# A change to a kernel

A Trainium2 kernel in raw Bass. Each change is traced through the code before it is run; then its result is given, and at the end why.

## The inputs

From the reference program:

~~~python
D_MODEL = 1024
BATCH = 1
SEQ = 512
DEPTH = 2
N_MIXERS = 2
N_GDN_LAYERS = (DEPTH + N_MIXERS - 1) // N_MIXERS
N_MLA_LAYERS = DEPTH // N_MIXERS
GDN_HEADS = 8
GDN_HEAD_DIM = 128
GDN_KEY_DIM = GDN_HEADS * GDN_HEAD_DIM
GDN_VALUE_DIM = GDN_HEADS * GDN_HEAD_DIM
GDN_CONV = 4
GDN_CHUNK = 64
GDN_IN = 2 * GDN_KEY_DIM + 2 * GDN_VALUE_DIM + 2 * GDN_HEADS
MLA_HEADS = 8
MLA_NOPE = 128
MLA_ROPE = 64
MLA_V = 128
MLA_Q_RANK = 384
MLA_KV_RANK = 256
MLA_IN = MLA_Q_RANK + MLA_KV_RANK + MLA_ROPE
ROPE_THETA = 10000.0
Q_BLOCK = 128
D_FF = ((8 * D_MODEL + 3 * 256 - 1) // (3 * 256)) * 256
N_MOD = 6
EPS = 1e-6
CHUNK = 64
MEM_LEN = 256
NEG_INF = -1e30
A_Q_HEADS = 8
A_KV_HEADS = 2
A_HEAD_DIM = 64
A_WINDOW = 128
A_WIN_CHUNKS = A_WINDOW // CHUNK
A_WIDTH = A_Q_HEADS * A_HEAD_DIM
B_HEADS = 4
B_KEY_DIM = 128
B_VAL_DIM = 128
B_WIDTH = B_HEADS * B_VAL_DIM
ROT_BASE = 10000.0
C_WIDTH = D_MODEL
C_CONV = 3
X_HEADS = 4
X_HEAD_DIM = D_MODEL // X_HEADS
ODD_IN = 4 * C_WIDTH
def setup_inputs(seed=0):
    out = dict(first_inputs(seed))
    for name, value in second_inputs(seed + 1).items():
        if name != "x":
            out[name + "_2"] = value
    return out
def setup_inputs(seed=0):
    import zlib
    import numpy as np
    out = dict(_drawn_inputs(seed))
    spreads = {}
    factors = {'gdn_norm_g': 3.212,
     'mla_q_norm_g': 8.0,
     'mla_kv_norm_g': 6.393,
     'e_norm_2': 5.453,
     'e_sink_2': 64.0,
     'o_norm_2': 17.451,
     'o_conv_b_2': 64.0,
     'c_norm_2': 8.0,
     'c_mem_norm_2': 8.0,
     'final_norm_2': 29.912}
    for name, (base, spread) in spreads.items():
        noise = np.random.default_rng([zlib.crc32(name.encode()), seed]).standard_normal(out[name].shape)
        drawn = base * np.exp(spread * noise) if base else spread * noise
        out[name] = __import__('jax').numpy.asarray(drawn.astype(out[name].dtype))
    for name, factor in factors.items():
        out[name] = (out[name] * factor).astype(out[name].dtype)
    return out
~~~

## The kernel

This version passes the check below. Parts that the changes do not touch are left out, as marked.

~~~python
from contextlib import ExitStack, contextmanager
import numpy as np
import concourse.bass as bass
from concourse import mybir
ALU = mybir.AluOpType
ACT = mybir.ActivationFunctionType
AX_X = mybir.AxisListType.X
F32 = mybir.dt.float32
F32R = mybir.dt.float32r
I32 = mybir.dt.int32
P = 128
T = 512
TT = T // P
D = 1024
KD = D // P
# ... lines 16 to 18 left out
MEM = 256
# ... lines 20 to 27 left out
def tables():
# ... lines 29 to 50 left out
    ang = (inv[:, None] * np.arange(T, dtype=f)[None, :]).astype(f).astype(np.float64)
# ... lines 52 to 61 left out
    cols = np.stack([np.tile(inv_rope, 4),
                     np.tile(np.repeat(np.array([1.0, -1.0], f), 32), 2)], 1).astype(f)
    return square, wide, cols
VEC_A = [("ada_b0", 48), ("ada_b1", 48), ("c", 8), ("conv_w0", 8), ("conv_w1", 8), ("conv_w2", 8)]
VEC_B = [("mix0", 8), ("mix1", 8), ("ffn0", 8), ("ffn1", 8), ("gdn_norm", 1), ("q_norm", 3),
# ... lines 67 to 74 left out
SLAB0, USE0 = {}, {}
_s = _u = 0
for _name, _n in PLAN:
    SLAB0[_name], USE0[_name] = _s, _u
    _s += _n
    _u += {"ab": 0, "mla": 24}.get(_name, _n)
NORM_OF = {"mix0": 0, "ffn0": 1, "mix1": 2, "ffn1": 3, "e": 4, "x0": 5, "o": 6, "x1": 7}
# ... lines 82 to 88 stand in the diff
ADA_HEAD = 8
ADA_LAYER = 6 * D // ADA_COLS
class Own:
    def __init__(self, eng, sem):
        self.eng, self.sem, self.base, self.off, self.n = eng, sem, 0, 0, 0
    def __call__(self, ins):
        ins.then_inc(self.sem, 1)
        self.n += 1
        return self.n
    def settle(self, n=None):
        self.eng.wait_ge(self.sem, self.off + self.base + (self.n if n is None else n))
# ... lines 100 to 107 stand in the diff
        self.base, self.off, self.n = outer + per * count, 0, 0
def build(nc, a, out):
    ctx = ExitStack()
    with ctx:
        def sb(name, shape, dt=F32):
            return ctx.enter_context(nc.sbuf_tensor(name, shape, dt))
        def sem(name):
            return ctx.enter_context(nc.semaphore(name))
        xT = sb("xT", [P, KD, T])
        hH, hL = sb("hH", [P, KD, T], F32R), sb("hL", [P, KD, T], F32R)
# ... lines 118 to 125 left out
        WIDE = sb("WIDE", [P, 8, T])
        adaw = [WIDE[:, 4 * n:4 * n + 4].rearrange("p a (b t) -> p (a b) t", t=ADA_COLS) for n in range(2)]
        adaacc = sb("adaacc", [P, 2, ADA_COLS])
        A = sb("A", [P, 18, T])
# ... lines 130 to 139 left out
        at, col = 0, {}
        for group, base in ((VEC_A, 0), (VEC_B, P)):
            at = base
# ... lines 143 to 146 left out
        modT = sb("modT", [P, 2 * 48])
        gainA = sb("gainA", [P, 4, KD])
        zeros8, ones8 = sb("zeros8", [P, KD]), sb("ones8", [P, KD])
# ... lines 150 to 152 left out
        bc8 = sb("bc8", [P, 3, 8])
        cw = sb("cw", [P, 24, 4])
# ... lines 155 to 158 left out
        S = sb("S", [P, 2, P])
# ... lines 160 to 162 left out
        banks = [ctx.enter_context(nc.psum_tensor(f"bank{n}", [P, T], F32)) for n in range(8)]
        acc, SS, B3, B4, B5, B6, B7 = banks[:2], banks[2], *banks[3:]
        rstd, tn = B6, (B4, B5)
        w_loaded = [sem(f"w_loaded{n}") for n in range(2)]
        w_begun = sem("w_begun")
        w_high = sem("w_high")
        w_split = sem("w_split")
        slab_done = sem("slab_done")
# ... lines 171 to 177 stand in the diff
        rstd_ready, t_ready, hh_ready, h_ready = sem("rstd_ready"), sem("t_ready"), sem("hh_ready"), sem("h_ready")
        yt_ready, yh_ready, y_ready = sem("yt_ready"), sem("yh_ready"), sem("y_ready")
        mod_ready = sem("mod_ready")
        sc_ready, nm_ready, exp_done, pn_ready = sem("sc_ready"), sem("nm_ready"), sem("exp_done"), sem("pn_ready")
        tr_ready, pt_ready, pv_done = sem("tr_ready"), sem("pt_ready"), sem("pv_done")
        sil_ready, u_ready, vec_ready, f_norm = sem("sil_ready"), sem("u_ready"), sem("vec_ready"), sem("f_norm")
        r_vt, r_qk, r_vtok, r_sc, r_scm, r_pv, r_osq, r_oss, r_ors = (
            sem(f"r_{n}") for n in ("vt", "qk", "vtok", "sc", "scm", "pv", "osq", "oss", "ors"))
        x_memt, x_memp, x_memhi, x_vp, x_vtok, x_pv = (sem(f"x_{n}") for n in ("memt", "memp", "memhi", "vp", "vtok", "pv"))
        out_done = sem("out_done")
        g = {n: sem("g_" + n) for n in (
# ... lines 189 to 191 left out
        m = {n: sem("m_" + n) for n in (
# ... lines 193 to 199 left out
        def _(sp):
            def load(s, slot, src, kc, cols=P):
                if not isinstance(s, int) or s >= 2:
                    sp.wait_ge(w_split, s - 1)
                sp.dma_start(slab_view(stage[slot], kc, cols), src).then_inc(w_loaded[slot], 16)
            def load_ada(n, slot, layer, at):
                if not isinstance(n, int) or n >= 2:
                    sp.wait_ge(ada_summed, n - 1)
                src = a["ada_w"][layer].rearrange("(k p) (n c) -> n p k c", p=P, c=ADA_COLS)
                sp.dma_start(adaw[slot], src[at]).then_inc(ada_loaded[slot], 16)
# ... lines 210 to 214 left out
            def ffn_loads(f):
                for half in range(2):
# ... lines 217 to 220 left out
                    def turn(i, ada):
                        load(s0 + i * 2, 0, gate[i + HALF * half], KD)
                        load(s0 + i * 2 + 1, 1, up[i + HALF * half], KD)
                        if ada:
                            for j in range(2):
                                n = 12 * half + i * 2 + j
                                load_ada(ADA_LAYER + n, j, 1, n)
                    if f == 0:
                        with sp.Fori(0, 6) as i:
                            turn(i, True)
                        with sp.Fori(6, HALF) as i:
                            turn(i, False)
                    else:
                        with sp.Fori(0, HALF) as i:
                            turn(i, False)
# ... lines 236 to 269 stand in the diff
                for j in range(4):
                    load(SLAB0["gdn"] + i * 4 + j, j % 2, vin[i + 8 * j], KD)
            def head_ada(i):
                for j in range(2):
                    load_ada(ADA_HEAD + i * 2 + j, j, 0, ADA_HEAD + i * 2 + j)
            head_slabs(0)
            with sp.Fori(0, 7) as i:
# ... lines 277 to 320 left out
        def _(pool):
# ... lines 322 to 339 left out
        def _(pe):
            pe.sem_inc(tr_ready, 2)
            pe.sem_inc(pv_done, 2)
            def free(b, uses):
                pe.wait_ge(taken[b], uses + 1)
# ... lines 345 to 352 left out
            def slab(s, slot, uses, xh, xl, kc=KD, n=T):
                pe.wait_ge(w_split, s + 1)
                free(slot, uses)
                product(acc[slot], slot, xh, xl, kc, n).then_inc(slab_done, 1)
            def first_pair(which, s, uses):
# ... lines 358 to 360 left out
                for k in range(KD):
                    pe.wait_ge(h_ready, KD * NORM_OF[which] + k + 1)
                    for j in range(2):
                        h, l = slab_view(wH[j], KD)[:, k, :], slab_view(wL[j], KD)[:, k, :]
                        pe.matmul(acc[j][:], h, hH[:, k, :], start=k == 0, stop=False)
                        pe.matmul(acc[j][:], h, hL[:, k, :], start=False, stop=False)
                        mm = pe.matmul(acc[j][:], l, hH[:, k, :], start=False, stop=k == KD - 1)
                        if k == KD - 1:
                            mm.then_inc(slab_done, 1)
            def turn_over(bank, tiles, width=P):
# ... lines 371 to 380 stand in the diff
                pe.wait_ge(sq_ready, 9 * r + 1)
                pe.matmul(SS[:], ones, sq[:, 1, :], start=True, stop=False).then_inc(ss_done, 1)
            def squares(slot, count, last=False):
                pe.wait_ge(sq_ready, count)
                pe.matmul(SS[:], ones, sq[:, slot, :], start=False, stop=last).then_inc(ss_done, 1)
            def norm_squares(r):
                squares_first(r)
                squares(1, 9 * r + 1)
                for k in range(KD):
                    squares(k % 2, 9 * r + k + 2, k == KD - 1)
# ... lines 391 to 401 left out
            def ffn(f, r):
                for half in range(2):
                    name = f"f{f}{half}up"
                    s0, u0 = SLAB0[name], USE0[name]
                    def turn(i, ada, first=False):
                        if first:
                            first_pair(f"ffn{f}", s0, u0 // 2)
                        else:
                            for j in range(2):
                                slab(s0 + i * 2 + j, j, u0 // 2 + i, hH, hL)
                        if ada:
                            for j in range(2):
                                ada_group(ADA_LAYER + 12 * half + i * 2 + j, j)
# ... lines 415 to 417 left out
                    if f == 0:
                        with pe.Fori(peeled, 6) as i:
                            turn(i, True)
                        with pe.Fori(6, HALF) as i:
                            turn(i, False)
                    else:
                        with pe.Fori(peeled, HALF) as i:
                            turn(i, False)
# ... lines 426 to 432 stand in the diff
            pe.wait_ge(x_in, 16)
            xtok = A[:, 0:8].rearrange("p (t a) c -> p t (a c)", t=TT)
            for k in range(KD):
# ... lines 436 to 444 stand in the diff
                for k in range(KD):
                    h, l = slab_view(wH[k // 4], 4, 16)[:, k % 4], slab_view(wL[k // 4], 4, 16)[:, k % 4]
                    o, c = B3[:, 16 * t:16 * t + 16], slice(t * P, (t + 1) * P)
                    pe.matmul(o, hH[:, k, c], h, start=k == 0, stop=False)
                    pe.matmul(o, hL[:, k, c], h, start=False, stop=False)
                    mm = pe.matmul(o, hH[:, k, c], l, start=False, stop=k == KD - 1)
            mm.then_inc(slab_done, 2)
# ... lines 452 to 454 left out
            pe.matmul(B4[:, 32:64], table("chunk_of"), gflat, start=True, stop=True).then_inc(g["gsum"], 1)
            q, k_, v, gs, E, dec, attn, LT, X, XT, ktok, wT, Pm, vn = (A[:, n] for n in range(14))
            def head_sums(i, chunks):
                for c in chunks:
# ... lines 459 to 466 left out
                    if k == KD - 1:
                        mm.then_inc(slab_done, 1)
            def head_squares(i):
                for j, bank in enumerate((B3, B4)):
                    pe.wait_ge(g["sq"], i * 2 + j + 1)
                    pe.matmul(bank[:], ones, sq[:, j, :], start=True, stop=True).then_inc(g["ss"], 1)
            def head(i, ahead):
# ... lines 474 to 486 stand in the diff
                        c = slice(t * P, (t + 1) * P)
                        mm = pe.matmul(bank[:, c], k_[:, c], rhs[:, c], start=True, stop=True)
                    mm.then_inc(g["gram"], 1)
                pe.wait_ge(g["erow"], i + 1)
                turn_over(B6, [vraw[:, t * P:(t + 1) * P] for t in range(TT)])
                turn_over(B7, [k_[:, t * P:(t + 1) * P] for t in range(TT)]).then_inc(g["wtok"], 1)
                fill(7, 9)
                pe.wait_ge(g["xt"], i * LEVELS + 1)
                turn_over(B5, [XT[:, t * P:(t + 1) * P] for t in range(TT)]).then_inc(g["xp"], 1)
# ... lines 496 to 694 left out
            def cross(r):
                base = UNIT0[f"x{r}"]
# ... lines 697 to 700 left out
                def turn(i):
                    s0, u0 = SLAB0[f"x{r}"] + i * 6, USE0[f"x{r}"] // 2 + i * 3
                    for j in range(2):
                        slab(s0 + j, j, u0, memH, memL, n=MEM)
                    for j in range(2):
                        slab(s0 + 2 + j, j, u0 + 1, memH, memL, n=MEM)
                    if isinstance(i, int):
                        first_pair(f"x{r}", s0 + 4, u0 + 2)
                    else:
                        for j in range(2):
                            slab(s0 + 4 + j, j, u0 + 2, hH, hL)
                    free(0, u0 + 3)
                    free(1, u0 + 3)
                    for t in range(2):
                        for c in range(2):
                            mm = pe.transpose(B7[:, t * MEM + c * P:t * MEM + (c + 1) * P], vtx[:, c, t * P:(t + 1) * P], ident)
                    mm.then_inc(x_vp, 1)
                    def score(u, bank):
                        for c in range(2):
                            mm = pe.matmul(bank[:, 0:MEM], qx[:, c, u * P:(u + 1) * P], kx[:, c, :], start=c == 0, stop=c == 1)
                        return mm
                    def pv(u):
                        if u < TT - 1:
                            return
                        pe.wait_ge(x_vtok, r * 4 + i + 1)
                        for c in range(2):
                            pe.wait_ge(y_ready, 24 + 16 * r + i * 2 + c - 1)
                            for b in range(2):
                                mm = pe.matmul((SS, B7)[c][:], vx[:, b, c * P:(c + 1) * P], ptx[:, b, :], start=b == 0, stop=b == 1)
                            mm.then_inc(x_pv, 1)
                    attend(base + i * TT, TT, score, [2] * TT, pv)
# ... lines 732 to 750 left out
            for k in range(KD):
# ... lines 752 to 754 left out
                turn_over((B4, B5)[k % 2], [A[:, k, t * P:(t + 1) * P] for t in range(TT)]).then_inc(turned, 1)
        @block.scalar
        def _(act):
# ... lines 758 to 760 left out
            def inv_sqrt(ready, count, out, in_, mean, times=1.0, load=True):
                if load:
                    act.preload_act_table_set(LN_EXP)
                act.wait_ge(ready, count)
# ... lines 765 to 767 left out
            def square_x(k, slot, r, count):
                act.wait_ge(ss_done, 10 * r + count + 1)
                act.activation(sq[:, slot, :], xT[:, k, :], ACT.Square).then_inc(sq_ready, 1)
            def squares_of_x(r, before):
                for k in range(KD):
                    act.wait_ge(x_ready, before + k + 1)
# ... lines 774 to 782 stand in the diff
                        act.activation(hH[:, i * 2 + j, :], tn[j][:], ACT.Identity,
                                       bias=shift[:, bass.ds(i * 2 + j, 1)]).then_inc(hh_ready, 1)
            def residual(name, r):
                u0 = USE0[name] // 2
                with act.Fori(0, KD // 2) as i:
                    for j in range(2):
                        act.wait_ge(taken[j], u0 + i + 2)
                        square_x(i * 2 + j, j, r, i * 2 + j)
            def high_y(n, chunk, src=None):
# ... lines 792 to 794 left out
                act.activation(yH[:, chunk, :], src, ACT.Copy).then_inc(yh_ready, 1)
            YT_SKIP = [0]
            def copy_sum(b, s, out, func=ACT.Copy, n=T, wait=slab_done):
                if func == ACT.Silu:
                    act.preload_act_table_set(SILU)
                act.wait_ge(wait, s + 1)
                act.activation(out, acc[b][:, 0:n], func).then_inc(taken[b], 1)
            def ffn(f, r):
                for half in range(2):
                    s0, u0 = SLAB0[f"f{f}{half}up"], USE0[f"f{f}{half}up"] // 2
                    with act.Fori(0, HALF) as i:
                        copy_sum(0, s0 + i * 2, A[:, 0], ACT.Silu)
                        act.wait_ge(taken[1], u0 + i + 2)
                        act.activation(uH[:, i, :], A[:, 1], ACT.Copy).then_inc(sil_ready, 1)
# ... lines 809 to 821 stand in the diff
            own.settle()
            act.activation(tmp8[:, 3], tmp8[:, 3], ACT.Ln, bias=1.0).then_inc(g["sp"], 1)
            act.wait_ge(g["gsum"], 1)
            gc = B4[:, 0:32].rearrange("p (t h) -> p t h", h=8)
            act.activation(tmp8[:, 0], gc, ACT.Exp).then_inc(g["gexp"], 1)
# ... lines 827 to 841 left out
            def head_rnorms(i):
                for j, (bank, times) in enumerate(((B3, P ** -0.5), (B4, 1.0))):
                    inv_sqrt(g["ss"], i * 2 + j + 1, tb[:, j, :], bank[:], 1.0, times, load=j == 0).then_inc(g["rn"], 1)
            def head(i, ahead):
# ... lines 846 to 851 left out
                act.activation(wT, B3[:], ACT.Copy, scale=-1.0).then_inc(g["wt"], 1)
                if ahead:
                    act.preload_act_table_set(SILU)
                for c in range(8):
                    rows, tile = slice(64 * (c % 2), 64 * (c % 2) + 64), slice(c // 2 * P, (c // 2 + 1) * P)
                    act.wait_ge(g["v_ps"], i * 8 + c + 1)
                    act.activation(vn[rows, tile], B4[rows, tile], ACT.Copy).then_inc(g["vn"], 1)
# ... lines 859 to 866 left out
                inv_sqrt(g["oss"], i + 1, ors, B7[:], 1.0 / P, load=not ahead).then_inc(g["ors"], 1)
# ... lines 868 to 880 left out
            head(7, False)
            residual("gdn_out", 1)
            norm("ffn0", modT[:, 24:32])
            ffn(0, 2)
            act.wait_ge(mod_ready, 2)
# ... lines 886 to 895 stand in the diff
            inv_sqrt(m["ss"], 3, tb[:, 0, :], B3[:], 1.0 / 384).then_inc(m["rs"], 1)
            inv_sqrt(m["ss"], 5, tb[:, 1, :], B4[:], 1.0 / 256, load=False).then_inc(m["rs"], 1)
            act.wait_ge(slab_done, SLAB0["mla_in"] + 6)
            for j in range(5):
                act.wait_ge(m["c"], j + 2)
                act.activation(hH[:, j, :], A[:, j], ACT.Copy).then_inc(m["chi"], 1)
            def attend(base, units, scale, widths, sink=None, pt=None):
                for u in range(units + 1):
                    if u < units:
# ... lines 905 to 907 left out
                        act.wait_ge(nm_ready, base + u + 1)
                        act.wait_ge(tr_ready, base + u + 1)
                        ins = act.activation(A[:, PROB[u % 2], 0:n], (B3, B4)[u % 2][:, 0:n], ACT.Exp, scale=scale,
                                             bias=nm[:, u % 2:u % 2 + 1], accum_out=esum[:, u % 2:u % 2 + 1])
# ... lines 912 to 914 left out
                    if u >= 1:
                        w = u - 1
                        act.wait_ge(tr_ready, base + w + 3)
                        n = widths[w] * P
                        if pt is None:
                            act.wait_ge(pv_done, base + w + 1)
                            act.activation(A[:, PT[w % 2], 0:n], (B5, B6)[w % 2][:, 0:n], ACT.Copy).then_inc(pt_ready, 1)
                        else:
                            act.activation(pt(w), (B5, B6)[w % 2][:, 0:n].rearrange("p (b c) -> p b c", c=P),
                                           ACT.Copy).then_inc(pt_ready, 1)
            qn, kn = A[:, 0:2], A[:, 3:5]
            with act.Fori(0, 4) as i:
                for n in range(2):
                    copy_sum(n, i * 5 + n, qn[:, n], wait=m["part"])
                for n in range(2):
                    copy_sum(n, i * 5 + 2 + n, kn[:, n], wait=m["part"])
                copy_sum(0, i * 5 + 4, A[:, 6], wait=m["part"])
                copy_sum(1, SLAB0["mla"] + i * 2 + 1, A[:, 7])
                base = UNIT0["mla"] + i * 8
# ... lines 934 to 955 left out
            with act.Fori(0, 4) as i:
# ... lines 957 to 960 left out
                act.activation(A[:, 14, 0:TT * 64].rearrange("p (t c) -> p t c", c=64), vtk[:, i // 2], ACT.Copy).then_inc(m["g"], 1)
# ... lines 962 to 964 left out
            def memory_rows(r):
                mtok = A[:, 8:12].rearrange("p (t a) c -> p t (a c)", t=2)
                dump = A[:, 12:14].rearrange("p a c -> p (a c)")
                act.dma_start(mtok, a["mem_2"][0].rearrange("(t p) d -> p t d", p=P)).then_inc(mem_in, 16)
                act.wait_ge(mem_in, 16 * (r + 1))
# ... lines 970 to 977 left out
            def memory_high(r):
                for n in range(4):
                    act.wait_ge(x_memp, r * 4 + n + 1)
                    for k in range(2):
                        f = 2 * n + k
                        act.activation(memH[:, f], (B3, B7)[n % 2][:, k * MEM:(k + 1) * MEM], ACT.Copy,
                                       scale=col[f"cm{r}"][:, f:f + 1]).then_inc(x_memhi, 1)
            memory_rows(0)
            with act.Fori(0, 4) as i, own.each(i, 1, 4):
# ... lines 987 to 990 left out
                act.activation(A[:, 3], B7[:], ACT.Copy).then_inc(r_vtok, 1)
                act.wait_ge(r_pv, i * 4 + 4)
                act.activation(sq[:, 0, :], B5[:], ACT.Square).then_inc(r_osq, 1)
                inv_sqrt(r_oss, i + 1, tb[:, 1, :], B6[:], 1.0 / P).then_inc(r_ors, 1)
                high_y(20 + i, 4 + i)
# ... lines 996 to 1006 stand in the diff
                           pt=lambda u: A[:, 5:7, u * P:(u + 1) * P])
# ... lines 1008 to 1013 stand in the diff
            YT_SKIP[0] = 16
            memory_rows(1)
            with act.Fori(0, 8) as i:
                s = SLAB0["o"] + i * 4
                copy_sum(0, s, A[:, 0])
                copy_sum(1, s + 1, A[:, 1])
# ... lines 1020 to 1026 left out
            for k in range(KD):
                act.wait_ge(turned, 9 + k + 1)
                act.activation(otok[:, :, k * P:(k + 1) * P], (B4, B5)[k % 2][:].rearrange("p (t c) -> p t c", c=P),
                               ACT.Copy).then_inc(turned_out, 1)
# ... lines 1031 to 1034 left out
        def _(dve):
            own = Own(dve, dve_own)
            for b in range(2):
                dve.sem_inc(taken[b], 1)
# ... lines 1039 to 1044 left out
            def ada_sum(n, half, slot, rows=range(KD)):
                if 0 in rows:
                    dve.wait_ge(ada_loaded[slot], (half + 1) * 16)
                for k in rows:
                    if k == 0:
                        ins = dve.tensor_scalar(adaacc[:, slot], adaw[slot][:, 0], cT[:, 0:1], None, ALU.mult)
                    else:
                        own.settle()
                        ins = dve.scalar_tensor_tensor(out=adaacc[:, slot], in0=adaw[slot][:, k], scalar=cT[:, k:k + 1],
                                                       in1=adaacc[:, slot], op0=ALU.mult, op1=ALU.add)
                    if k < KD - 1:
# ... lines 1056 to 1064 stand in the diff
                own(dve.scalar_tensor_tensor(out=gainA[:, n], in0=modT[:, at:at + 8], scalar=1.0, in1=gain,
                                             op0=ALU.add, op1=ALU.mult))
            def norm(which, gain, shift):
# ... lines 1068 to 1084 stand in the diff
                s0, u0 = SLAB0[name], USE0[name]
                if squares:
                    zero_squares()
                with dve.Fori(0, KD // 2) as i:
                    for j in range(2):
                        k = i * 2 + j
                        dve.wait_ge(slab_done, s0 + i * 2 + j + 1)
                        dve.scalar_tensor_tensor(out=xT[:, k, :], in0=acc[j][:], scalar=gate[:, bass.ds(k, 1)], in1=xT[:, k, :],
                                                 op0=ALU.mult, op1=ALU.add).then_inc(taken[j], 1)
            def low_y(n, chunk, src=None):
                dve.wait_ge(yh_ready, n + 1)
                dve.tensor_tensor(yL[:, chunk, :], yt[:] if src is None else src, yH[:, chunk, :].bitcast(F32),
                                  ALU.subtract).then_inc(y_ready, 1)
                dve.wait_ge(y_ready, n + 1)
            def ffn(f):
                for half in range(2):
                    s0, u0 = SLAB0[f"f{f}{half}up"], USE0[f"f{f}{half}up"] // 2
                    done = HALF * (2 * f + half)
                    def turn(i, ada):
                        n0 = ADA_LAYER + 12 * half
                        if ada:
                            for j in range(2):
                                ada_sum(n0 + i * 2 + j, n0 // 2 + i, j)
                        dve.wait_ge(taken[0], u0 + i + 2)
                        dve.wait_ge(slab_done, s0 + i * 2 + 2)
                        dve.tensor_tensor(A[:, 1], acc[1][:], A[:, 0], ALU.mult).then_inc(taken[1], 1)
                        dve.wait_ge(sil_ready, done + i + 1)
                        dve.tensor_tensor(uL[:, i, :], A[:, 1], uH[:, i, :].bitcast(F32), ALU.subtract).then_inc(u_ready, 1)
                        dve.wait_ge(u_ready, done + i + 1)
                        if ada:
                            for j in range(2):
                                own(ada_write(n0 + i * 2 + j, j, n0 + i * 2 + 2))
                    if f == 0:
                        with dve.Fori(0, 6) as i, own.each(i, 16, 6):
                            turn(i, True)
                        with dve.Fori(6, HALF) as i:
                            turn(i, False)
                    else:
                        with dve.Fori(0, HALF) as i:
                            turn(i, False)
                    residual(f"f{f}{half}down", modT[:, 48 * f + 40:48 * f + 48], half == 1)
            own(dve.memset(zeros8[:], 0.0))
# ... lines 1127 to 1145 stand in the diff
            own.settle()
            dve.tensor_tensor(tmp8[:, 2], tmp8[:, 1], tmp8[:, 2], ALU.max).then_inc(g["azb"], 1)
            dve.wait_ge(g["eb"], 1)
            own(dve.tensor_scalar(tok[:, 1], tmp8[:, 0], 1.0, None, ALU.add))
            own.settle()
            own(dve.reciprocal(tok[:, 1], tok[:, 1]))
            dve.wait_ge(g["sp"], 1)
# ... lines 1153 to 1172 left out
            def conv(i, j, taps):
                row = (q, k_, vraw)[j]
                if 3 in taps:
                    dve.wait_ge(taken[j % 2], USE0["gdn"] // 2 + i * 2 + j // 2 + 2)
# ... lines 1177 to 1245 left out
                own(dve.scalar_tensor_tensor(out=LT, in0=B6[:], scalar=col["gdn_norm"], in1=ors, op0=ALU.mult, op1=ALU.mult))
# ... lines 1247 to 1267 left out
            ang, turns = A[:, 0], A[:, 1]
# ... lines 1269 to 1281 left out
            dve.tensor_scalar(ang, ang, 3.1415925, -3.1415925, ALU.min, ALU.max).then_inc(m["ang"], 1)
# ... lines 1283 to 1285 left out
            dve.tensor_tensor(turns, turns, ang, ALU.max).then_inc(m["ang"], 1)
# ... lines 1287 to 1302 left out
            for j in range(5):
                dve.wait_ge(m["rs"], 1 if j < 3 else 2)
                gain = col["q_norm"][:, j:j + 1] if j < 3 else col["kv_norm"][:, j - 3:j - 2]
# ... lines 1306 to 1332 left out
            with dve.Fori(0, 4) as i, own.each(i, 2 + 16, 4):
# ... lines 1334 to 1337 left out
                base = UNIT0["mla"] + i * 8
# ... lines 1339 to 1346 left out
                dve.scalar_tensor_tensor(out=xT[:, k, :], in0=xT[:, k, :], scalar=col["final"][:, k:k + 1], in1=rstd[:],
                                         op0=ALU.mult, op1=ALU.mult).then_inc(x_ready, 1)
# ... lines 1349 to 1351 left out
            with dve.Fori(0, 4) as i, own.each(i, 8 * 4, 4):
                base = UNIT0["e"] + i * 8
                attend(base, 8, 64 ** -0.5, [1, 2, 2, 2] * 2, sink=lambda u: bc8[:, 2, bass.ds(i * 2 + u // TT, 1)])
                dve.wait_ge(pv_done, base + 10)
                dve.tensor_tensor(yt[:], B7[:], A[:, 7], ALU.mult).then_inc(yt_ready, 1)
                low_y(16 + i, i)
            def memory_low(r):
                for n in range(4):
                    dve.wait_ge(x_memhi, r * 8 + 2 * n + 2)
                    for k in range(2):
                        f = 2 * n + k
                        dve.scalar_tensor_tensor(out=memL[:, f], in0=(B3, B7)[n % 2][:, k * MEM:(k + 1) * MEM],
                                                 scalar=col[f"cm{r}"][:, f:f + 1], in1=memH[:, f].bitcast(F32),
                                                 op0=ALU.mult, op1=ALU.subtract).then_inc(x_memt, 1)
            with dve.Fori(0, 4) as i, own.each(i, 3, 4):
                for j in range(2):
                    u = USE0["e_b"] // 2 + i * 2
                    dve.wait_ge(slab_done, SLAB0["e_b"] + i * 4 + j + 1)
                    rotate(A[:, j], tb[:, 0, :], acc[j], WIDE[:, 2], WIDE[:, 3], 64, lambda ins: ins.then_inc(taken[j], 1))
                    own.settle()
                    dve.wait_ge(taken[j], u + 2)
                    dve.tensor_tensor(A[:, j], A[:, j], tb[:, 0, :], ALU.add).then_inc(r_qk, 1)
                    dve.wait_ge(r_qk, i * 2 + j + 1)
                for t in range(TT):
# ... lines 1376 to 1379 left out
                    dve.tensor_tensor(A[:, 5 + t % 2, 0:n], (B3, B4)[t % 2][:, 0:n], WIDE[:, 4 + i, 0:n], ALU.mult).then_inc(r_scm, 1)
                dve.wait_ge(r_ors, i + 1)
                own(dve.tensor_tensor(A[:, 7], B5[:], tb[:, 1, :], ALU.mult))
                own.settle()
                dve.tensor_tensor(yt[:], A[:, 7], A[:, 4], ALU.mult).then_inc(yt_ready, 1)
                low_y(20 + i, 4 + i)
# ... lines 1386 to 1402 stand in the diff
            own(dve.memset(pads[:, 0, 0:2], 0.0))
            own.settle()
            with dve.Fori(0, 8) as i, own.each(i, 5, 8):
                u = USE0["o"] // 2 + i * 2
                dve.wait_ge(taken[1], u + 2)
                dve.wait_ge(slab_done, SLAB0["o"] + i * 4 + 3)
                dve.tensor_tensor(pads[:, 0, 2:2 + T], acc[0][:], A[:, 1], ALU.mult).then_inc(taken[0], 1)
                dve.wait_ge(taken[0], u + 3)
# ... lines 1411 to 1419 left out
                dve.wait_ge(taken[1], u + 3)
# ... lines 1421 to 1429 left out
                dve.scalar_tensor_tensor(out=A[:, k], in0=xT[:, k, :], scalar=col["final2"][:, k:k + 1], in1=rstd[:],
                                         op0=ALU.mult, op1=ALU.mult).then_inc(f_norm, 1)
def pieces_of(x, bits=8, n=4):
    out = []
    for _ in range(n):
        scale = 2.0 ** (bits - 1 - np.floor(np.log2(x)))
        out.append(float(np.floor(x * scale) / scale))
# ... lines 1437 to 1453 stand in the diff
    }
def kernel(**inputs):
    import concourse.bacc as bacc
    from concourse.bass_utils import run_bass_kernel_spmd
    nc = bacc.Bacc("TRN2", target_bir_lowering=False, num_devices=1)
# ... lines 1459 to 1468 left out
~~~

## The check

Each version is built for the chip and then run in the instruction-level simulator with its race detector on. The run must end, and the outputs must be finite and agree with the reference within bounds. A version can fail by a data race, a semaphore race, a deadlock, NaN or inf, wrong values, a read of memory that it has not written, or a refusal by the build. The simulator fills memory that was never written with NaN and refuses most reads of bytes that still belong to an earlier tile. The race detector takes semaphore waits and drains, with what follows from them, as order. Queue order serves between TensorE's matmuls and transposes, except in the row-tile case below; on another engine it does not order a compute instruction's write after an earlier compute instruction's read, whatever the distance. It also counts as data races, when nothing orders them, two engines on one PSUM bank and 32-partition quadrant, reads included; two matmuls from different row tiles of one tiling mode into one bank and quadrant; and two Pool instructions in which different Q7 cores both read or both write the same 16 partitions, the cores being counted from each operand's start partition. A wait on an engine's compute instruction covers its earlier compute instructions. Most reads of SBUF or PSUM bytes last written under another tensor's name are refused, padding included.

## Change 1, to the kernel above

~~~diff
--- before.py
+++ after.py
@@ -82,7 +82,6 @@
 RUN_OF = {"mix0": 0, "ffn0": 1, "mix1": 2, "ffn1": 3, "e": 5, "x0": 6, "o": 7, "x1": 8}
 UNIT0 = {"mla": 0, "e": 32, "x0": 64, "x1": 80}
 PROB, PT = (8, 9), (10, 11)
-VEC_LOADS = len(VEC_A) + len(VEC_B) + 4
 VEC_ROWS = P + sum(n for _, n in VEC_B)
 TWO_PI = 2 * np.pi
 ADA_COLS = 256
@@ -100,8 +99,9 @@
     def now(self):
         return self.off + self.base + self.n
     @contextmanager
-    def each(self, i, per, count):
-        outer, self.base = self.base + self.n, self.base + self.n
+    def each(self, i, per, count, start=0):
+        outer = self.base + self.n
+        self.base = outer - start * per
         self.n, self.off = 0, i * per
         yield
         assert self.n == per, (self.n, per)
@@ -171,7 +171,8 @@
         taken = [sem(f"taken{n}") for n in range(2)]
         ada_loaded = [sem(f"ada_loaded{n}") for n in range(2)]
         ada_summed, ada_cols = sem("ada_summed"), sem("ada_cols")
-        small_in, x_in, vec_in, wide_in, mem_in = (sem(n) for n in ("small_in", "x_in", "vec_in", "wide_in", "mem_in"))
+        small_in, x_in, vec_in, par_in, wide_in, mem_in = (
+            sem(n) for n in ("small_in", "x_in", "vec_in", "par_in", "wide_in", "mem_in"))
         turned, turned_out = sem("turned"), sem("turned_out")
         act_own, dve_own, pe_own = sem("act_own"), sem("dve_own"), sem("pe_own")
         x_ready, sq_ready, ss_done = sem("x_ready"), sem("sq_ready"), sem("ss_done")
@@ -236,34 +237,20 @@
                     residual_loads(f"f{f}{half}down", a["ffn_w_down"][f][HALF * P * half:HALF * P * (half + 1), :], HALF)
             sp.dma_start(tab[:], a["square"]).then_inc(small_in, 16)
             sp.dma_start(cols2[:], a["cols"]).then_inc(small_in, 16)
-            vecs = {"c": a["c"][0], "gdn_norm": a["gdn_norm_g"][0], "q_norm": a["mla_q_norm_g"][0],
-                    "kv_norm": a["mla_kv_norm_g"][0], "final": a["final_norm_g"], "e_norm": a["e_norm_2"][0],
-                    "o_norm": a["o_norm_2"][0], "final2": a["final_norm_2"], "conv_b": a["o_conv_b_2"][0]}
-            for n in range(2):
-                vecs |= {f"ada_b{n}": a["ada_b"][n], f"mix{n}": a["norm_mix_g"][n], f"ffn{n}": a["norm_ffn_g"][n],
-                         f"cn{n}": a["c_norm_2"][n], f"cm{n}": a["c_mem_norm_2"][n]}
-            for n in range(3):
-                vecs[f"conv_w{n}"] = a["o_conv_w_2"][0][n]
-            rowtiles = [A[:, 16, 0:P], A[:, 17, 0:P]]
-            loads = 0
-            for tile, group in zip(rowtiles, (VEC_A, VEC_B)):
-                at = 0
-                for name, n in group:
-                    sp.dma_start(tile[at:at + n, :], vecs[name].rearrange("(n c) -> n c", c=P)).then_inc(vec_in, 16)
-                    at += n
-                    loads += 1
-            assert loads == len(VEC_A) + len(VEC_B)
-            sp.dma_start(bc8[:, 0, :], a["gdn_a_log"].broadcast_to((P, 8))).then_inc(vec_in, 16)
-            sp.dma_start(bc8[:, 1, :], a["gdn_dt_bias"].broadcast_to((P, 8))).then_inc(vec_in, 16)
-            sp.dma_start(bc8[:, 2, :], a["e_sink_2"].broadcast_to((P, 8))).then_inc(vec_in, 16)
-            sp.dma_start(cw[:], a["gdn_conv_w"][0].rearrange("(n p) c -> p n c", p=P)).then_inc(vec_in, 16)
+            sp.dma_start(A[:, 16, 0:P], a["vectors"][0:P, :]).then_inc(vec_in, 16)
+            sp.dma_start(A[0:VEC_ROWS - P, 17, 0:P], a["vectors"][P:VEC_ROWS, :]).then_inc(vec_in, 16)
             sp.dma_start(A[:, 0:8].rearrange("p (t a) c -> p t (a c)", t=TT),
                          a["x"][0].rearrange("(t p) d -> p t d", p=P)).then_inc(x_in, 16)
-            for n in range(ADA_HEAD):
-                if n == 2:
-                    win = a["gdn_w_in"][0]
-                    for j in range(2):
-                        load(j, j, win[512 * j:512 * (j + 1), 4 * D:4 * D + 16].rearrange("(k p) c -> p k c", p=P), 4, 16)
+            for n in range(2):
+                load_ada(n, n, 0, n)
+            sp.dma_start(bc8[:, 0, :], a["gdn_a_log"].broadcast_to((P, 8))).then_inc(par_in, 16)
+            sp.dma_start(bc8[:, 1, :], a["gdn_dt_bias"].broadcast_to((P, 8))).then_inc(par_in, 16)
+            sp.dma_start(bc8[:, 2, :], a["e_sink_2"].broadcast_to((P, 8))).then_inc(par_in, 16)
+            sp.dma_start(cw[:], a["gdn_conv_w"][0].rearrange("(n p) c -> p n c", p=P)).then_inc(par_in, 16)
+            win = a["gdn_w_in"][0]
+            for j in range(2):
+                load(j, j, win[512 * j:512 * (j + 1), 4 * D:4 * D + 16].rearrange("(k p) c -> p k c", p=P), 4, 16)
+            for n in range(2, ADA_HEAD):
                 load_ada(n, n % 2, 0, n)
             vin = by_cols(win[:, 0:4 * D])
             def head_slabs(i):
@@ -371,10 +358,10 @@
                 for n, tile in enumerate(tiles):
                     mm = pe.transpose(bank[:, n * width:(n + 1) * width], tile, ident)
                 return mm
-            def ada_group(n, slot):
+            def ada_group(n, slot, bank=SS):
                 pe.wait_ge(ada_summed, n + 1)
                 for c in range(2):
-                    mm = pe.matmul(SS[:, 2 * slot + c:2 * slot + c + 1], adaacc[:, slot, c * P:(c + 1) * P],
+                    mm = pe.matmul(bank[:, 2 * slot + c:2 * slot + c + 1], adaacc[:, slot, c * P:(c + 1) * P],
                                    ones[:, 0:1], start=True, stop=True)
                 mm.then_inc(ada_cols, 1)
             def squares_first(r):
@@ -426,7 +413,7 @@
                     pe.wait_ge(u_ready, HALF * (2 * f + half + 1))
                     residual(f"f{f}{half}down", uH, uL, HALF, r if half else None)
             pe.wait_ge(small_in, 32)
-            pe.wait_ge(vec_in, 16 * VEC_LOADS)
+            pe.wait_ge(vec_in, 32)
             pe.transpose(B3[:, 0:P], A[:, 16, 0:P], ident)
             rows = VEC_ROWS - P
             pe.transpose(B3[:, P:VEC_ROWS], A[0:rows, 17, 0:P], ident[0:rows, 0:rows]).then_inc(turned, 1)
@@ -436,9 +423,9 @@
                 if k >= 2:
                     pe.wait_ge(x_ready, k - 1)
                 turn_over((B4, B5)[k % 2], [xtok[:, t, k * P:(k + 1) * P] for t in range(TT)]).then_inc(turned, 1)
+            norm_squares(0)
             for n in range(ADA_HEAD):
-                ada_group(n, n % 2)
-            norm_squares(0)
+                ada_group(n, n % 2, (B7, B3)[n % 2])
             pe.wait_ge(h_ready, 8)
             pe.wait_ge(w_split, 2)
             for t in range(TT):
@@ -474,13 +461,14 @@
                 def fill(*chunks):
                     if ahead:
                         head_sums(i + 1, range(*chunks))
+                fill(0, 5)
                 pe.wait_ge(g["head"], i + 1)
                 for t in range(TT):
                     pe.matmul(B6[:, t * P:(t + 1) * P], hs[:, 4, t:t + 1].broadcast_to((P, P)), table("upto"), start=True, stop=True)
                 for t in range(TT):
                     mm = pe.matmul(B5[:, t * P:(t + 1) * P], hs[:, 1, t:t + 1].broadcast_to((P, P)), ident, start=True, stop=True)
                 mm.then_inc(g["rows"], 1)
-                fill(0, 7)
+                fill(5, 7)
                 pe.wait_ge(g["kb"], i + 1)
                 for bank, rhs in ((B3, Pm), (B4, q)):
                     for t in range(TT):
@@ -774,9 +762,10 @@
                     square_x(k, k % 2, r, k)
             def rstd_of(r):
                 inv_sqrt(ss_done, 10 * r + 10, rstd[:], SS[:], 1.0 / D).then_inc(rstd_ready, 1)
-            def norm(which, shift):
+            def norm(which, shift, have_rstd=False):
                 n = NORM_OF[which]
-                rstd_of(RUN_OF[which])
+                if not have_rstd:
+                    rstd_of(RUN_OF[which])
                 with act.Fori(0, KD // 2) as i:
                     for j in range(2):
                         act.wait_ge(t_ready, 8 * n + i * 2 + j + 1)
@@ -809,13 +798,16 @@
                 residual(f"f{f}1down", r)
             act.wait_ge(vec_ready, 1)
             act.activation(cT[:], col["c"], ACT.Silu).then_inc(m["c"], 1)
+            for k in range(KD):
+                act.wait_ge(turned, k + 2)
+                act.activation(xT[:, k, :], (B4, B5)[k % 2][:], ACT.Copy).then_inc(x_ready, 1)
             squares_of_x(0, 0)
             norm("mix0", modT[:, 0:8])
             act.preload_act_table_set(LN_EXP)
             ab = B3[:, 0:64].rearrange("p (t h) -> p t h", h=16)
             act.wait_ge(g["azb"], 1)
             act.activation(tmp8[:, 0], ab[:, :, 8:16], ACT.Exp, scale=-1.0).then_inc(g["eb"], 1)
-            act.wait_ge(vec_ready, 1)
+            act.wait_ge(par_in, 64)
             own(act.activation(bc8[:, 0, :], bc8[:, 0, :], ACT.Exp))
             act.wait_ge(g["azb"], 1)
             own(act.activation(tmp8[:, 3], tmp8[:, 2], ACT.Exp, scale=-1.0))
@@ -886,10 +878,11 @@
             norm("mix1", modT[:, 48:56])
             act.dma_start(A[:, 11].bitcast(I32), a["positions"].broadcast_to((P, T))).then_inc(wide_in, 16)
             act.dma_start(WIDE[:, 2:8], a["wide"].rearrange("p (a c) -> p a c", c=T)).then_inc(wide_in, 16)
-            act.wait_ge(m["ang"], 2)
-            act.activation(WIDE[:, 1], A[:, 0], ACT.Sin).then_inc(m["sin"], 1)
-            act.activation(WIDE[:, 0], A[:, 1], ACT.Sin, scale=-1.0, bias=float(np.pi / 2)).then_inc(m["sin"], 1)
             for j in range(5):
+                if j == 3:
+                    act.wait_ge(m["ang"], 2)
+                    act.activation(WIDE[:, 1], A[:, 0], ACT.Sin).then_inc(m["sin"], 1)
+                    act.activation(WIDE[:, 0], A[:, 1], ACT.Sin, scale=-1.0, bias=float(np.pi / 2)).then_inc(m["sin"], 1)
                 copy_sum(j % 2, SLAB0["mla_in"] + j, A[:, 12 + j])
                 act.wait_ge(taken[j % 2], (USE0["mla_in"] + j) // 2 + 2)
                 act.activation(A[:, 6 + j], A[:, 12 + j], ACT.Square).then_inc(m["sq"], 1)
@@ -996,11 +989,16 @@
             memory_high(0)
             residual("e_out", 6)
             def cross(r, run):
-                norm(f"x{r}", zeros8)
-                with act.Fori(0, 4) as i:
+                def keys(i):
+                    for c in range(2):
+                        copy_sum(c, SLAB0[f"x{r}"] + i * 6 + c, A[:, 2, c * MEM:(c + 1) * MEM], n=MEM)
+                rstd_of(RUN_OF[f"x{r}"])
+                keys(0)
+                norm(f"x{r}", zeros8, have_rstd=True)
+                def turn(i):
                     s = SLAB0[f"x{r}"] + i * 6
-                    for c in range(2):
-                        copy_sum(c, s + c, A[:, 2, c * MEM:(c + 1) * MEM], n=MEM)
+                    if not isinstance(i, int):
+                        keys(i)
                     for c in range(2):
                         copy_sum(c, s + 4 + c, A[:, c])
                     attend(UNIT0[f"x{r}"] + i * TT, TT, MEM ** -0.5, [2] * TT,
@@ -1008,6 +1006,9 @@
                     for c in range(2):
                         act.wait_ge(x_pv, r * 8 + i * 2 + c + 1)
                         high_y(0, i * 2 + c, (SS, B7)[c][:])
+                turn(0)
+                with act.Fori(1, 4) as i:
+                    turn(i)
                 residual(f"x{r}_out", run)
             cross(0, 7)
             norm("o", zeros8)
@@ -1056,9 +1057,9 @@
                         own(ins)
                     else:
                         ins.then_inc(ada_summed, 1)
-            def ada_write(n, slot, groups):
+            def ada_write(n, slot, groups, bank=SS):
                 dve.wait_ge(ada_cols, groups)
-                return dve.tensor_tensor(modT[:, bass.ds(n * 2, 2)], SS[:, 2 * slot:2 * slot + 2],
+                return dve.tensor_tensor(modT[:, bass.ds(n * 2, 2)], bank[:, 2 * slot:2 * slot + 2],
                                          vec[:, bass.ds(n * 2, 2)], ALU.add)
             def gain_of(n, gain, at):
                 own.settle()
@@ -1068,17 +1069,23 @@
                 n = NORM_OF[which]
                 own.settle()
                 dve.wait_ge(rstd_ready, RUN_OF[which] + 1)
-                with dve.Fori(0, KD // 2) as i:
+                def product_of(k, j):
+                    dve.scalar_tensor_tensor(out=tn[j][:], in0=xT[:, k, :], scalar=gain[:, bass.ds(k, 1)], in1=rstd[:],
+                                             op0=ALU.mult, op1=ALU.mult).then_inc(t_ready, 1)
+                def low(k, j):
+                    dve.wait_ge(hh_ready, 8 * n + k + 1)
+                    dve.scalar_tensor_tensor(out=hL[:, k, :], in0=tn[j][:], scalar=shift[:, bass.ds(k, 1)],
+                                             in1=hH[:, k, :].bitcast(F32), op0=ALU.add, op1=ALU.subtract).then_inc(h_ready, 1)
+                for j in range(2):
+                    product_of(j, j)
+                with dve.Fori(0, KD // 2 - 1) as i:
                     for j in range(2):
-                        k = i * 2 + j
-                        dve.scalar_tensor_tensor(out=tn[j][:], in0=xT[:, k, :], scalar=gain[:, bass.ds(k, 1)], in1=rstd[:],
-                                                 op0=ALU.mult, op1=ALU.mult).then_inc(t_ready, 1)
-                    for j in range(2):
-                        k = i * 2 + j
-                        dve.wait_ge(hh_ready, 8 * n + i * 2 + j + 1)
-                        dve.scalar_tensor_tensor(out=hL[:, k, :], in0=tn[j][:], scalar=shift[:, bass.ds(k, 1)],
-                                                 in1=hH[:, k, :].bitcast(F32), op0=ALU.add, op1=ALU.subtract).then_inc(h_ready, 1)
-                    dve.wait_ge(h_ready, 8 * n + i * 2 + 2)
+                        low(i * 2 + j, j)
+                        dve.wait_ge(h_ready, 8 * n + i * 2 + j + 1)
+                        product_of(i * 2 + 2 + j, j)
+                for j in range(2):
+                    low(KD - 2 + j, j)
+                dve.wait_ge(h_ready, 8 * n + KD)
             def zero_squares():
                 dve.memset(sq[:, 1, :], 0.0).then_inc(sq_ready, 1)
             def residual(name, gate, squares=True):
@@ -1127,19 +1134,20 @@
             own(dve.memset(ones8[:], 1.0))
             dve.wait_ge(turned, 1)
             dve.tensor_copy(vec[:, 0:VEC_ROWS], B3[:, 0:VEC_ROWS]).then_inc(vec_ready, 1)
-            for k in range(KD):
-                dve.wait_ge(turned, k + 2)
-                dve.tensor_copy(xT[:, k, :], (B4, B5)[k % 2][:]).then_inc(x_ready, 1)
+            zero_squares()
             dve.wait_ge(m["c"], 1)
             dve.wait_ge(vec_ready, 1)
             for n in range(ADA_HEAD):
                 ada_sum(n, n // 2, n % 2)
-                own(ada_write(n, n % 2, n + 1))
+                if n:
+                    own(ada_write(n - 1, (n - 1) % 2, n, (B7, B3)[(n - 1) % 2]))
+            own(ada_write(ADA_HEAD - 1, (ADA_HEAD - 1) % 2, ADA_HEAD, (B7, B3)[(ADA_HEAD - 1) % 2]))
             gain_of(0, col["mix0"], 8)
-            zero_squares()
+            dve.wait_ge(x_ready, KD)
             norm("mix0", gainA[:, 0], modT[:, 0:8])
             ab = B3[:, 0:64].rearrange("p (t h) -> p t h", h=16)
             dve.wait_ge(slab_done, 2)
+            dve.wait_ge(par_in, 64)
             own(dve.tensor_tensor(tmp8[:, 1], ab[:, :, 0:8], bc8[:, 1, :].unsqueeze(1).broadcast_to((P, TT, 8)), ALU.add))
             own.settle()
             own(dve.tensor_scalar(tmp8[:, 2], tmp8[:, 1], -1.0, None, ALU.mult))
@@ -1386,17 +1394,23 @@
             memory_low(0)
             residual("e_out", ones8)
             def cross(r):
+                def values(i):
+                    for c in range(2):
+                        dve.wait_ge(slab_done, SLAB0[f"x{r}"] + i * 6 + 3 + c)
+                        dve.tensor_copy(A[:, 4, c * MEM:(c + 1) * MEM], acc[c][:, 0:MEM]).then_inc(taken[c], 1)
+                values(0)
                 norm(f"x{r}", col[f"cn{r}"], zeros8)
-                with dve.Fori(0, 4) as i, own.each(i, 8, 4):
-                    s = SLAB0[f"x{r}"] + i * 6
-                    for c in range(2):
-                        dve.wait_ge(slab_done, s + 3 + c)
-                        dve.tensor_copy(A[:, 4, c * MEM:(c + 1) * MEM], acc[c][:, 0:MEM]).then_inc(taken[c], 1)
+                def turn(i):
+                    if not isinstance(i, int):
+                        values(i)
                     dve.wait_ge(x_vp, r * 4 + i + 1)
                     dve.tensor_copy(A[:, 3], B7[:]).then_inc(x_vtok, 1)
                     attend(UNIT0[f"x{r}"] + i * TT, TT, MEM ** -0.5, [2] * TT)
                     for c in range(2):
                         low_y(24 + 16 * r + i * 2 + c, i * 2 + c, (SS, B7)[c][:])
+                turn(0)
+                with dve.Fori(1, 4) as i, own.each(i, 8, 3, 1):
+                    turn(i)
                 residual(f"x{r}_out", ones8)
             cross(0)
             norm("o", col["o_norm"], zeros8)
@@ -1437,17 +1451,26 @@
         x -= out[-1]
     return out + [float(np.float32(x))]
 INPUTS = [
-    "x", "c", "positions", "ada_w", "ada_b", "norm_mix_g", "norm_ffn_g", "gdn_w_in", "gdn_conv_w", "gdn_a_log",
-    "gdn_dt_bias", "gdn_norm_g", "gdn_w_out", "mla_w_in", "mla_q_norm_g", "mla_kv_norm_g", "mla_w_uq", "mla_w_ukv",
-    "mla_w_out", "ffn_w_gate", "ffn_w_up", "ffn_w_down", "final_norm_g", "mem_2", "e_norm_2", "e_w_in_2", "e_sink_2",
-    "e_w_out_2", "o_norm_2", "o_w_in_2", "o_conv_w_2", "o_conv_b_2", "o_w_out_2", "c_norm_2", "c_mem_norm_2",
-    "c_wq_2", "c_wkv_2", "c_wo_2", "final_norm_2",
+    "x", "positions", "ada_w", "gdn_w_in", "gdn_conv_w", "gdn_a_log",
+    "gdn_dt_bias", "gdn_w_out", "mla_w_in", "mla_w_uq", "mla_w_ukv",
+    "mla_w_out", "ffn_w_gate", "ffn_w_up", "ffn_w_down", "mem_2", "e_w_in_2", "e_sink_2",
+    "e_w_out_2", "o_w_in_2", "o_w_out_2",
+    "c_wq_2", "c_wkv_2", "c_wo_2",
 ]
 def laid_out(inputs):
     uq = np.asarray(inputs["mla_w_uq"]).reshape(384, 4, 2, 192)
     ukv = np.asarray(inputs["mla_w_ukv"]).reshape(256, 4, 2, 2, P)
     rope = np.asarray(inputs["mla_w_in"])[0][:, 5 * P:]
+    vecs = {"c": inputs["c"][0], "gdn_norm": inputs["gdn_norm_g"][0], "q_norm": inputs["mla_q_norm_g"][0],
+            "kv_norm": inputs["mla_kv_norm_g"][0], "final": inputs["final_norm_g"], "e_norm": inputs["e_norm_2"][0],
+            "o_norm": inputs["o_norm_2"][0], "final2": inputs["final_norm_2"], "conv_b": inputs["o_conv_b_2"][0]}
+    for n in range(2):
+        vecs |= {f"ada_b{n}": inputs["ada_b"][n], f"mix{n}": inputs["norm_mix_g"][n], f"ffn{n}": inputs["norm_ffn_g"][n],
+                 f"cn{n}": inputs["c_norm_2"][n], f"cm{n}": inputs["c_mem_norm_2"][n]}
+    for n in range(3):
+        vecs[f"conv_w{n}"] = inputs["o_conv_w_2"][0][n]
     return {
+        "vectors": np.concatenate([np.asarray(vecs[name]).reshape(-1, P) for name, _ in VEC_A + VEC_B], 0),
         "mla_w_rope": np.concatenate([rope, rope], 1),
         "mla_w_uq": np.concatenate([uq[..., :P].reshape(384, 4, 2 * P), uq[..., P:].reshape(384, 4, P)], 2).reshape(384, -1),
         "mla_w_ukv": np.ascontiguousarray(ukv.transpose(0, 1, 3, 2, 4)).reshape(256, -1),
~~~

### Trace

1. The hunks, in order.
- `VEC_LOADS` is removed; `Own.each` gains `start`; semaphore `par_in` is added.
- SP: two `vectors` loads on `vec_in`, four parameter loads on `par_in` after the first two `load_ada`.
- PE: `ada_group` takes a bank; `vec_in` wait becomes 32; `norm_squares(0)` moves before the ada groups, now on B7/B3; `fill(0, 5)` moves before `g["head"]`.
- ACT: `have_rstd`; the xT copies from B4/B5 move here; `par_in` wait; the Sin pair moves to `j == 3`; `cross` peels `keys(0)` and turn 0.
- DVE: `ada_write` takes a bank and lags one group; `norm` is pipelined on `tn` (B4, B5); `zero_squares()` moves up; waits on `x_ready`, `par_in`; `cross` peels `values(0)` and turn 0.
- Host: `vectors` is concatenated.

2. Loads. Two DMAs on `vec_in` give 32, four on `par_in` give 64; both waits are full counts. VEC_A has 48+48+8+8+8+8 = 128 rows, so `vectors[0:P]` is VEC_A. ACT and DVE wait `par_in` 64 before `bc8`; DVE's later reads of `cw` and `bc8[:, 2]` follow that wait. Does DVE's read of `bc8[:, 1]` meet ACT's write of `bc8[:, 0]`? The bytes differ and lie in SBUF.

3. `Own.each(i, 8, 3, 1)`: `base = outer - 8`, `off = 8i`. Trip 1 starts at `outer`, trip 3 at `outer + 16`, and the exit sets `outer + 24`. The peeled turn's 8 increments are already in `outer`.

4. xT copies on ACT. Copy k waits `turned >= k + 2`. PE's turn k waits `x_ready >= k - 1`, which is copy k-2 out of the same bank. `squares_of_x(0, 0)` waits `x_ready >= k + 1` before square k. Is there a cycle? ACT first waits `vec_ready`, which needs only `turned` 1. Square k waits `ss_done >= k + 1`; `squares_first(0)` needs `sq_ready` 1, now given by DVE straight after the vec copy. Does the memset's increment race ACT's? Square 0 needs `ss_done` 1, which needs `sq_ready` 1, so the memset is first. DVE's first writes to B4/B5 follow `x_ready >= 8`.

5. Ada head loop. DVE runs sum 0, sum 1, write 0, sum 2, write 1, up to sum 7, write 6, write 7. PE group n waits `ada_summed >= n + 1`, after the squares, none of which wait on this loop.
- `adaacc[:, slot]`: sum 2 overwrites slot 0, read by group 0. Write 0 precedes it and waits `ada_cols >= 1`. Sum 7 follows write 5's `ada_cols >= 6`, which covers group 5.
- Bank reuse: group 2 writes B7 and write 0 reads it. Sum 2's `own.settle()` at k=1 waits for all own counts including write 0, and `ada_summed` 3 comes later. Group 7 on B3 against write 5 closes through sum 7's settle.
- Write n reads one bank while group n+1 uses the other.
- B3 first use: group 1 against DVE's vec copy. `dve.wait_ge(vec_ready, 1)` precedes sum 1, so `ada_summed` 2 covers it.
- The `ab` matmuls into B3 wait `h_ready >= 8`; `norm` begins with `own.settle()`, covering write 7.

6. Pipelined DVE `norm`, n = 0. Products 0 (B4) and 1 (B5); trip 0: low 0, wait `h_ready` 1, product 2 into B4, low 1, wait 2, product 3 into B5. Trip 2 ends with products 6 and 7; then lows 6, 7 and wait 8. `t_ready` rises in k order, eight times. The Trainium skill, PSUM — Partial Sum Buffer, states that two engines on one bank and quadrant collide, reads included. Product k+2 follows `hh_ready >= k + 1`, ACT's finished read of that bank, and ACT's read k+2 waits `t_ready >= k + 3`. DVE's low k+2 waits `hh_ready >= k + 3`, and ACT's wait on the product stands behind it. `rstd` (B6) is read after `rstd_ready`. Each bank has one engine at a time.

7. `cross` slabs. PE's turn 0 runs slabs s0, s0+1 (keys, `free(j, u0)`), s0+2, s0+3 (values, `free(j, u0+1)`, i.e. `taken >= u0 + 2`), then `first_pair` on `h_ready`. New ACT order: rstd, keys, norm. New DVE order: residual, values, norm. Values need slab s0+3, which needs ACT's keys, which need rstd, which needs the squares of the residual. DVE has issued that residual, provided PE runs those squares before `turn(0)`; the residual body on PE is left out. ACT's norm then waits `t_ready` from DVE, which has finished values. The chain has no cycle. `taken` increments keep the order residual, keys, values, q, because each slab waits for the previous count.

8. Destinations of the moved copies, r = 0. `keys(0)` writes `A[:, 2]`, `values(0)` writes `A[:, 4]`. DVE last read `A[:, 4]` in `tensor_tensor(yt[:], A[:, 7], A[:, 4])` with `yt_ready`. Is the write ordered after it? `low_y` waits `yh_ready`, which ACT's `high_y` raises; its wait lines (792 to 794) are left out. A second route: `low_y` ends with `wait_ge(y_ready, n + 1)` on a later DVE compute instruction, and a wait on an engine's compute instruction covers its earlier compute instructions. PE's reads of `A[:, 2]` are covered by ACT's `slab_done` wait in `copy_sum`.

9. r = 1. The `o` loop touches `A[:, 0]`, `A[:, 1]` and rows in left-out lines. `memory_rows(1)` uses `A[:, 8:14]`. `keys(0)` waits `slab_done` for a slab after all `o_out` slabs, and ACT's `residual` waited on `taken` counts raised by DVE's residual adds, which cover DVE's earlier reads. `values(0)` waits `slab_done >= s + 3`; that slab waited on ACT's key copy. Removing the norm from between loses no order here. PE reads `kx`, `vtx` after `free(0, u0 + 3)`, `free(1, u0 + 3)`.

10. `fill(0, 5)` before `g["head"]`. `head_sums(i + 1, ...)` accumulates into `acc` and raises `slab_done` at `k == KD - 1`. Chunks 0 to 6 still run in order, so counts are unchanged. Can chunks 0 to 4 wait on something that DVE or ACT issue only after `g["rows"]` of head i? The old code placed `fill(0, 7)` before `g["kb"]` but after `g["rows"]`. If Pool's weight split or ACT's `copy_sum` for those chunks stands behind a wait on `g["rows"]`, PE would stop. The bodies (lines 459 to 466, 846 to 851, 1177 to 1245) are left out; no printed line shows such a wait.

11. Sin pair at `j == 3`. ACT copies slabs 0 to 2 into `A[:, 12:15]` and squares into `A[:, 6:9]`; the angle uses `A[:, 0]`, `A[:, 1]` and positions in `A[:, 11]`. Square j=4 writes `A[:, 10]`, so row 11 stays untouched. Copies j=0..2 wait on `slab_done` and `taken`. Those slabs need `w_split`; whether its producer waits on `m["sin"]` is in left-out lines. `m["sin"]` still rises twice. The `WIDE[:, 0:2]` writes still follow `m["ang"] >= 2`. Further scratch rows of the angle code (lines 1269 to 1285) are not printed; a row among 6 to 8 or 12 to 14 would now be unordered against ACT's first three copies.

12. Legality. ACT copies fp32 from PSUM to SBUF, and `ada_write` has one PSUM input. SBUF use is unchanged; one semaphore is added. `xT` is written under its own name before its first read.

13. Weighing. No printed line yields a fault. The riskiest new access is PE's group n+2 writing B7 or B3 after DVE's lagged `ada_write` read; `own.settle()` inside `ada_sum`, ahead of `ada_summed`, closes it. The open points are step 11 (scratch rows, a possible data race) and step 10 (a possible deadlock), both resting on unprinted lines. The forecast is a pass.

Verdict before the run: it passes the check (chance of passing: 66 in 100).

### Result

The version passed the check.

## Why change 1 passed

A near version failed with a data race:

~~~text
PsumBankConflict: PSUM bank conflict (core 0): DVE READ(bank7) and the earlier PE WRITE(bank7) both use PSUM bank 7, partitions 0-31, and nothing orders them: the earlier instruction is PE instruction #48 and engine DVE is only synchronized with PE instructions through #46.
Prior Instruction I-1750 :  PE Matmult out=[dt.float32@bank7_set+3:[[512, 128], [1, 1]]] in=[dt.float32@tab_set+128:[[2048, 128], [1, 1]], dt.float32@adaacc_set+384:[[512, 128], [1, 128]]] start_tensor_calc=True stop_tensor_calc=True tile_size=(128, 128) tile_position=(0, 0)  update:S[ada_cols]++1
[cut]
~~~

From that version to this one:

~~~diff
--- before.py
+++ after.py
@@ -426,5 +426,5 @@
             norm_squares(0)
             for n in range(ADA_HEAD):
-                ada_group(n, n % 2, B7)
+                ada_group(n, n % 2, (B7, B3)[n % 2])
             pe.wait_ge(h_ready, 8)
             pe.wait_ge(w_split, 2)
@@ -1141,6 +1141,6 @@
                 ada_sum(n, n // 2, n % 2)
                 if n:
-                    own(ada_write(n - 1, (n - 1) % 2, n, B7))
-            own(ada_write(ADA_HEAD - 1, (ADA_HEAD - 1) % 2, ADA_HEAD, B7))
+                    own(ada_write(n - 1, (n - 1) % 2, n, (B7, B3)[(n - 1) % 2]))
+            own(ada_write(ADA_HEAD - 1, (ADA_HEAD - 1) % 2, ADA_HEAD, (B7, B3)[(ADA_HEAD - 1) % 2]))
             gain_of(0, col["mix0"], 8)
             dve.wait_ge(x_ready, KD)
~~~

The exposed place is the head ada loop, where `ada_write` now lags one group. DVE runs sum 0, sum 1, write 0. Sum 1 raises `ada_summed` to 2, which frees PE's group 1, while write 0 waits only on `dve.wait_ge(ada_cols, groups)` with `groups` 1. Group 1's matmuls and write 0's read are therefore unordered. The Trainium skill, PSUM — Partial Sum Buffer, states that two engines on one bank and quadrant collide even on disjoint columns, and the message applies that rule.

In the near version every group used `B7`. The message shows a DVE read of bank7 against PE matmul I-1750 into `bank7_set+3` from `adaacc_set+384`, updating `ada_cols`. Column 3 is `2 * slot + c` with slot 1, c 1, and 384 is 256 + 128, so this is an odd group. PE issues 2 + 32 transposes and 10 matmuls of `norm_squares(0)` first, 44 instructions, so group 0 ends at #46 and group 1 at #48: this is group 1 against write 0. DVE was synchronized through #46, and #48 is two matmuls later, one group.

`(B7, B3)[n % 2]` puts group n+1 in the other bank from write n. Group n+2 returns to the bank only after `ada_summed >= n + 3`, and `own.settle()` in that `ada_sum` covers write n. The old single-bank `SS` use was safe because write n preceded sum n+1, whose settle covered it. The simulator pass settles nothing about the chip.

The trace in hindsight. Step 5 decided it: "Write n reads one bank while group n+1 uses the other", with sum n+2's `own.settle()` closing reuse. Step 13 named the n+2 reuse as riskiest, but the near version broke at the n+1 overlap, which step 5 closed in one line. Steps 7, 10 and 11 rested on left-out lines: PE's residual body, `head_sums` with the head bodies, and the angle scratch rows. Step 8 leaned partly on `high_y`'s unprinted wait, but its `y_ready` route is printed. The pass settles, for the simulator, the deadlock doubt of step 10 and the race doubt of step 11.

To carry over. When a PSUM read is delayed by one trip so that it overlaps the next matmul group, check that the read and that group use different banks, since different columns of one bank are not enough. Then find the wait that orders the read before the bank's next write.
